# A change to a kernel

A Trainium2 kernel in Tile. Each change is traced through the code before it is run; then its result is given, and at the end why.

## The inputs

From the reference program:

~~~python
D_MODEL = 1024
BATCH = 1
SEQ = 1024
DEPTH = 2
GRID_W = 64
CTX_LEN = 256
N_MIXERS = 2
RET_HEADS = 4
RET_QK_DIM = D_MODEL // RET_HEADS
RET_V_DIM = 2 * D_MODEL // RET_HEADS
RET_CHUNK = 128
DECAY_EXP_FWD = 5.0
DECAY_EXP_BWD = 5.5
ROPE_BASE = 10000.0
CONV_WIDTH = 3
FFN_HIDDEN = -(-8 * D_MODEL // (3 * 256)) * 256
N_RET_LAYERS = (DEPTH + N_MIXERS - 1) // N_MIXERS
N_CONV_LAYERS = DEPTH // N_MIXERS
EPS = 1e-6
kernel_name = "hybrid_retention_shortconv_dit"
_drawn_inputs = setup_inputs
def setup_inputs(seed: int = 0) -> dict:
    key = jax.random.key(seed)
    ks = jax.random.split(key, 20)
    D, F = D_MODEL, FFN_HIDDEN
    nrm = jax.random.normal
    f32 = jnp.float32
    return {
        "x": nrm(ks[0], (BATCH, SEQ, D), f32),
        "c": nrm(ks[1], (BATCH, D), f32),
        "ctx": nrm(ks[2], (BATCH, CTX_LEN, D), f32),
        "c_ctx": nrm(ks[3], (D,), f32),
        "ada_w": nrm(ks[4], (DEPTH, D, 6 * D), f32) * (0.5 * D ** -0.5),
        "ada_b": nrm(ks[5], (DEPTH, 6 * D), f32) * 0.02,
        "norm_mix": 1.0 + 0.02 * nrm(ks[6], (DEPTH, D), f32),
        "norm_ffn": 1.0 + 0.02 * nrm(ks[7], (DEPTH, D), f32),
        "ret_w_qkvg": nrm(ks[8], (N_RET_LAYERS, D, 6 * D), f32) * D ** -0.5,
        "ret_w_o": nrm(ks[9], (N_RET_LAYERS, 2 * D, D), f32) * (2 * D) ** -0.5,
        "conv_w_in": nrm(ks[10], (N_CONV_LAYERS, D, 3 * D), f32) * D ** -0.5,
        "conv_w": nrm(ks[11], (N_CONV_LAYERS, CONV_WIDTH, D), f32) * CONV_WIDTH ** -0.5,
        "conv_w_out": nrm(ks[12], (N_CONV_LAYERS, D, D), f32) * D ** -0.5,
        "ffn_w1": nrm(ks[13], (DEPTH, D, F), f32) * D ** -0.5,
        "ffn_w3": nrm(ks[14], (DEPTH, D, F), f32) * D ** -0.5,
        "ffn_w2": nrm(ks[15], (DEPTH, F, D), f32) * F ** -0.5,
        "final_norm": 1.0 + 0.02 * nrm(ks[16], (D,), f32),
    }
def setup_inputs(seed=0):
    import zlib
    import numpy as np
    out = dict(_drawn_inputs(seed))
    spreads = {}
    factors = {'norm_mix': 3.885, 'norm_ffn': 6.457, 'final_norm': 2.85}
    for name, (base, spread) in spreads.items():
        noise = np.random.default_rng([zlib.crc32(name.encode()), seed]).standard_normal(out[name].shape)
        drawn = base * np.exp(spread * noise) if base else spread * noise
        out[name] = __import__('jax').numpy.asarray(drawn.astype(out[name].dtype))
    for name, factor in factors.items():
        out[name] = (out[name] * factor).astype(out[name].dtype)
    return out
~~~

## The kernel

This version passes the check below. Parts that the changes do not touch are left out, as marked.

~~~python
from collections import deque
from contextlib import ExitStack
import numpy as np
import concourse.bass as bass
import concourse.tile as tile
from concourse import mybir
from concourse._compat import with_exitstack
from concourse.masks import make_identity
F32 = mybir.dt.float32
F32R = mybir.dt.float32r
I32 = mybir.dt.int32
AF = mybir.ActivationFunctionType
ALU = mybir.AluOpType
P = 128
D = 1024
T = 1024
CTX = 256
TB = 512
NTB = T // TB
KT = D // P
HEADS = 4
DK = 256
DV = 512
NCH = T // P
NCX = CTX // P
FH = 2816
FT = FH // P
EPS = 1e-6
OT = HEADS * DV // P
ADA = ((0, 2), (0, 4), (0, 3), (0, 5), (1, 1), (1, 0), (1, 2), (1, 4), (1, 3), (1, 5))
C_ADAB = 0
C_NMIX = 96
C_NFFN = 112
C_FIN = 128
C_CONV = 136
N_COLS = 160
N_UNITS = 38
N_EXTRA = 6
N_TILES = 12
W_AHEAD = 8
G_AHEAD = 3
ADA_EARLY = 42
@with_exitstack
def hybrid_kernel(ctx: ExitStack, tc: tile.TileContext, a: dict):
    nc = tc.nc
    const = ctx.enter_context(tc.tile_pool(name="const", bufs=1))
    up = ctx.enter_context(tc.tile_pool(name="up", bufs=N_UNITS))
    tp = ctx.enter_context(tc.tile_pool(name="tp", bufs=N_TILES))
    sm = ctx.enter_context(tc.tile_pool(name="sm", bufs=4))
    dr = ctx.enter_context(tc.tile_pool(name="dr", bufs=1, space=bass.MemoryType.DRAM))
    pp = ctx.enter_context(
        tc.tile_pool(name="pp", bufs=8, space=bass.MemoryType.PSUM, reuse_waits="tile")
    )
    def unit():
        return up.tile([P, 2, 512], F32R, tag="u", name="u")
    def raw():
        return up.tile([P, 1024], F32, tag="u", name="raw")
    def ttile():
        return tp.tile([P, 512], F32, tag="t", name="tt")
    first_phase = ExitStack()
    extra = {"e": first_phase.enter_context(tc.tile_pool(name="ep", bufs=N_EXTRA))}
    def raw2():
        return extra["e"].tile([P, 1024], F32, tag="e", name="raw2")
    def next_phase():
        first_phase.close()
        extra["l"] = ctx.enter_context(tc.tile_pool(name="lp", bufs=2 * N_EXTRA))
    def ttile2():
        return extra["l"].tile([P, 512], F32, tag="l", name="t2")
    def bank():
        return pp.tile([P, 512], F32, tag="p", name="ps")
    cols = const.tile([P, N_COLS], F32, name="cols")
    nc.sync.dma_start(cols, a["cols"])
    cc = const.tile([P, KT, 2], F32, name="cc")
    nc.sync.dma_start(cc, a["cc"])
    sc = const.tile([P, KT, 2], F32, name="sc")
    nc.scalar.activation(sc, cc, AF.Silu)
    ident = const.tile([P, P], F32, name="ident")
    make_identity(nc, ident)
    ones = const.tile([P, P], F32, name="ones")
    nc.vector.memset(ones, 1.0)
    hooks = deque()
    def nothing():
        pass
    def unit_done(n=1):
        for _ in range(n):
            if hooks:
                work = hooks.popleft()
                work()
                if work is nothing:
                    return
    def flush():
        while hooks:
            hooks.popleft()()
    def split(dst_hi, dst_lo, src, eng=None):
        nc.scalar.copy(dst_hi, src)
        (eng or nc.vector).tensor_sub(dst_lo, src, dst_hi.bitcast(F32))
    def mm3(ps, w_hi, w_lo, x_hi, x_lo, first, last, group=True):
        kw = {} if group else {"skip_group_check": True}
        nc.tensor.matmul(ps, w_hi, x_lo, start=first, stop=False, **kw)
        nc.tensor.matmul(ps, w_lo, x_hi, start=False, stop=False, **kw)
        nc.tensor.matmul(ps, w_hi, x_hi, start=False, stop=last, **kw)
    def rsqrt(dst, v, n):
        s = sm.tile([P, 8], I32, tag="rs_i", name="rs_i")
# ... lines 104 to 109 left out
        for _ in range(3):
            u = sm.tile([P, 8], F32, tag="rs_u", name="rs_u")
# ... lines 112 to 118 left out
    def to_scale(s, gain):
        nc.vector.scalar_tensor_tensor(s, s, 1.0, gain, op0=ALU.add, op1=ALU.mult)
    def ada_raw(b):
        out = []
        for half in range(2):
            r = raw()
            nc.sync.dma_start(r, a["ada_w"][b, :, half * 1024 : (half + 1) * 1024])
            out += [r[:, k * 256 : (k + 1) * 256] for k in range(4)]
        return out
    mods = {k: const.tile([P, KT], F32, name=f"ada_{k[0]}_{k[1]}") for k in ADA}
    gains = {(0, 4): C_NFFN, (1, 1): C_NMIX + 8, (1, 4): C_NFFN + 8}
    c_row = const.tile([P, D], F32, name="c_row")
    ada_w, ada_sums = {}, {}
    def ada_load(t):
        if t < ADA_EARLY:
            r = raw()
            ada_w[t] = [r[:, :512], r[:, 512:]]
            nc.sync.dma_start(r, a["ada_t"][t])
        elif t < len(ADA) * KT:
            ada_w[t] = [ttile2(), ttile2()]
            for e in range(2):
                nc.sync.dma_start(ada_w[t][e], a["ada_t"][t][:, e * 512 : (e + 1) * 512])
    def ada_start():
        nc.sync.dma_start(c_row, a["c_row"].to_broadcast([P, D]))
        nc.scalar.activation(c_row, c_row, AF.Silu)
        ada_load(0)
        ada_load(1)
    def ada_next():
# ... lines 147 to 153 left out
        if ct == 0:
            ada_sums[i, n] = sm.tile([P, 2, KT], F32, tag="ada", name="ada")
# ... lines 156 to 169 left out
    def until(ready):
        while not ready():
            hooks.popleft()()
    def urgent(work):
        hooks.extendleft(reversed(work))
    def ada_both(i, chunk, mid=nothing):
# ... lines 176 to 194 left out
        out = const.tile([P, KT, 2], F32, name=f"adab_{i}_{chunk}")
# ... lines 196 to 200 left out
        return out
    def sq_add(acc, h, first, n=512, eng=nc.vector):
        if first:
            nc.scalar.activation(acc[:, :n], h, AF.Square)
        else:
            s = ttile()
            nc.scalar.activation(s[:, :n], h, AF.Square)
            eng.tensor_tensor(acc[:, :n], acc[:, :n], s[:, :n], op=ALU.add)
    def rstd(acc, nb, ps):
        for j in range(nb):
            nc.tensor.matmul(
                ps[:, j : j + 1], acc[:, j * P : (j + 1) * P], ones[:, 0:1],
                start=True, stop=True,
            )
        v = sm.tile([P, 8], F32, tag="rs_v", name="rs_v")
        nc.vector.tensor_scalar(
            v[:, :nb], ps[:, :nb], 1.0 / D, EPS, op0=ALU.mult, op1=ALU.add
        )
        y = sm.tile([P, 8], F32, tag="rs_y", name="rs_y")
        rsqrt(y[:, :nb], v[:, :nb], nb)
        return y
    def rstd_diag(acc, n):
        nb = n // P
        y = rstd(acc, nb, bank())
        dg = ttile()
        for j in range(nb):
            nc.vector.tensor_scalar(
                dg[:, j * P : (j + 1) * P], ident, y[:, j : j + 1], None, op0=ALU.mult
            )
        return dg
    def spread(dg, n):
        rb = bank()
        nc.tensor.matmul(rb[:, :n], ones, dg[:, :n], start=True, stop=True)
        return rb
    def modulated(dst_hi, dst_lo, h, s, sh, rb, n, eng=None):
        nc.vector.scalar_tensor_tensor(
            h, h, s, rb[:, :n], op0=ALU.mult, op1=ALU.mult
        )
        if eng is None:
            nc.scalar.activation(dst_hi, h, AF.Identity, bias=sh)
            nc.vector.scalar_tensor_tensor(
                dst_lo, h, sh, dst_hi.bitcast(F32), op0=ALU.add, op1=ALU.subtract
            )
        else:
            nc.scalar.activation(h, h, AF.Identity, bias=sh)
            split(dst_hi, dst_lo, h, eng)
    def load_raw(src, nk, alloc=raw):
        out = []
        for j in range(2):
            r = alloc()
            nc.sync.dma_start(r[:, : nk * P], src[:, j * nk * P : (j + 1) * nk * P])
            out.append(r)
        return out
# ... lines 254 to 256 left out
        def part(j, kt, n):
            if room[1] == 4:
                room[:] = unit(), 0
            u, used = room
            s = slice(used * P, (used + n) * P)
            split(u[:, 0, s], u[:, 1, s], raws[j][:, kt * P : (kt + n) * P])
            for k in range(n):
                c = slice((used + k) * P, (used + k + 1) * P)
                out[kt + k, j] = (u[:, 0, c], u[:, 1, c])
            room[1] += n
# ... lines 267 to 277 left out
    def load_pair(src, nk):
        out = {}
        for step in pair_steps(out, src, nk):
            step()
        return out
    def grouped(steps, n):
        def run(i):
            for step in steps[i : i + n]:
                step()
        return [lambda i=i: run(i) for i in range(0, len(steps), n)]
    def product(xs, w, nk, tb, j):
        ps = bank()
        for kt in range(nk):
            x = xs[kt, tb]
            mm3(ps, *w[kt, j], x[:, 0], x[:, 1], kt == 0, kt == nk - 1)
        return ps
    def linear(xs, nk, blocks, order, pops):
        ws = {}
        def weights(n):
            if n < len(blocks) and n not in ws:
                src = blocks[n][0]
                ws[n] = src if isinstance(src, dict) else load_pair(src, nk)
        weights(0)
        for tb in order:
# ... lines 302 to 308 left out
    def in_parts(src):
        u = unit()
        split(u[:, 0], u[:, 1], src)
        return u
    S_X = {1: (0, 0), 2: (1, 0), 3: (1, 1)}
    S_ALL = range(1, 8)
    S_AHEAD = 4
    def x_parts(xc, n, kt, t):
        u = unit()
        split(u[:, 0], u[:, 1], t)
        xc[n][kt] = u
    def x_sums(xc, b, kt):
        x11, x12, x21, x22 = (b[kt + 4 * i, j] for i in range(2) for j in range(2))
        def step(n, dst, p, q):
            nc.vector.tensor_sub(dst, p, q)
            x_parts(xc, n, kt, dst)
        def seven():
            nc.vector.tensor_sub(x21, x21, x12)
            step(7, x12, x12, x11)
# ... lines 328 to 332 left out
        }
    def winograd(xc, blocks, tail, alloc=raw, order=(0, 1), also=nothing):
        seq = [(0, 2), (0, 1)]
        for p in range(len(blocks)):
# ... lines 337 to 339 left out
        def load(p, j):
            if p < len(blocks):
                r = alloc()
                nc.sync.dma_start(r, blocks[p][0][:, j * 1024 : (j + 1) * 1024])
                raws[p] = [*raws.get(p, ()), r[:, :512], r[:, 512:]]
# ... lines 345 to 365 left out
        def loads():
            load(0, 0)
            load(0, 1)
        ahead = [loads] + [lambda i=i: weight(i) for i in range(S_AHEAD)]
        return ahead, lambda: winograd_products(xc, blocks, tail, seq, ws, weight, order, also)
    def winograd_products(xc, blocks, tail, seq, ws, weight, order, also):
        banks, m = {}, {}
        for i, (p, n) in enumerate(seq):
# ... lines 374 to 409 left out
    def spilled(name, *counts, shape=(P, 512)):
        if not counts:
            return dr.tile(list(shape), F32, name=name)
        return [spilled(f"{name}_{i}", *counts[1:], shape=shape) for i in range(counts[0])]
# ... lines 414 to 422 left out
    def piece(src):
        out = []
        for e in range(2):
            r = raw2()
            nc.sync.dma_start(r, src[:, e * 1024 : (e + 1) * 1024])
            out += [r[:, :512], r[:, 512:]]
        return out
# ... lines 430 to 433 left out
    acc = ttile()
    for kt, h in enumerate(ch):
# ... lines 436 to 442 left out
    def ctx_load(n):
        if n < 2 * len(ctx_blocks):
            c_raws[n] = piece(ctx_blocks[n // 2][n % 2])
    def ctx_weight(b, kt):
        if b < len(ctx_blocks):
            c_ws[b, kt] = in_parts(c_raws[2 * b + kt // 4][kt % 4])
    def middle():
        rb = spread(box["dg"], CTX)
        for kt, h in enumerate(ch):
            nc.vector.scalar_tensor_tensor(
                h, h, s1[:, kt, 1:2], rb[:, :CTX], op0=ALU.mult, op1=ALU.mult
            )
        ctx_load(0)
        ctx_load(1)
        for kt in range(4):
            ctx_weight(0, kt)
    sh1 = ada_both(0, 0, middle)
    ac = {}
    for kt, h in enumerate(ch):
# ... lines 462 to 472 left out
    def load_x(tb):
        for kt in range(KT):
            nc.sync.dma_start(xt[kt, tb], a["xT"][kt, tb])
    def x_hooks(tb):
        box = {}
        def sq(k2):
            if k2 == 0:
                box["acc"] = ttile()
            for kt in (2 * k2, 2 * k2 + 1):
                sq_add(box["acc"], xt[kt, tb], kt == 0, TB, nc.gpsimd)
        def diag():
            box["dg"] = rstd_diag(box["acc"], TB)
        def mod(k2):
            if k2 == 0:
                box["rb"] = spread(box["dg"], TB)
            for kt in (2 * k2, 2 * k2 + 1):
                h = xt[kt, tb]
                nc.vector.scalar_tensor_tensor(
                    h, h, s1[:, kt, 0:1], box["rb"], op0=ALU.mult, op1=ALU.mult
                )
                nc.scalar.activation(h, h, AF.Identity, bias=sh1[:, kt, 0:1])
# ... lines 494 to 498 left out
    def x_operand(n, kt):
        if n in S_X:
            i, j = S_X[n]
            x_parts(xc, n, kt, xt[kt + 4 * i, j])
            return
        if kt not in x_made:
            x_made[kt] = x_sums(xc, xt, kt)
        x_made[kt][n]()
    def operand_hooks(n):
        return [lambda kt=kt: x_operand(n, kt) for kt in range(4)]
    kdec = const.tile([P, HEADS, NCH + NCX, 2], F32, name="kdec")
    nc.scalar.dma_start(kdec, a["kdec"])
    odec = const.tile([P, HEADS, 2], F32, name="odec")
# ... lines 512 to 518 left out
    ss = [sm.tile([P, NCH], F32, name=f"ss{h}", bufs=1) for h in range(HEADS)]
    ys = [sm.tile([P, NCH], F32, name=f"ys{h}", bufs=1) for h in range(HEADS)]
    def chunk(n, d):
        return NCH + n if n < NCX else (n - NCX if d == 0 else NCH + NCX - 1 - n)
    def get(key, src):
        if key not in loaded:
            t = ttile2() if key[0] in roomy else ttile()
            nc.sync.dma_start(t, src)
            loaded[key] = t
    def load_update(h, n, d):
        c = chunk(n, d)
        get(("k", h, c // 2, d), k_d[h][c // 2])
        get(("v", h, c), v_d[h][c])
    def load_read(h, n, d):
        c = chunk(n, d)
        for m in range(2):
            get(("q", h, c // 4, m), q_d[h][m][c // 4])
        if d == 0:
            get(("s", h, c // 4), s_d[h][c // 4])
            get(("v", h, c), v_d[h][c])
    def value(h, c):
        if (h, c) not in vs:
            v = loaded["v", h, c]
            t = unit()
            nc.scalar.copy(t[:, 0], v)
            nc.gpsimd.tensor_sub(t[:, 1], v, t[:, 0].bitcast(F32))
            vs[h, c] = t
    def prepare_update(h, n, d):
        c = chunk(n, d)
        k = loaded["k", h, c // 2, d][:, (c % 2) * DK : (c % 2 + 1) * DK]
        kd = kdec[:, h, c, d : d + 1]
        pool, tag = (up, "u") if h == 0 and n <= NCX else (tp, "t")
        t = pool.tile([P, 2, DK], F32R, tag=tag, name="kh")
        nc.scalar.activation(t[:, 0], k, AF.Copy, scale=kd)
        nc.vector.scalar_tensor_tensor(
            t[:, 1], k, kd, t[:, 0].bitcast(F32), op0=ALU.mult, op1=ALU.subtract
        )
        kh[h, n, d] = t
        value(h, c)
    def prepare_read(h, n, d):
        if d == 0:
            value(h, chunk(n, d))
    def prepare_queries(h, n, d):
        c = chunk(n, d)
        if (h, c // 4) not in qh:
            qh[h, c // 4] = []
            for m in range(2):
                t = unit()
                split(t[:, 0], t[:, 1], loaded["q", h, c // 4, m])
                qh[h, c // 4].append(t)
        if d == 0 and (h, c // 4) not in sh:
            t = unit()
            split(t[:, 0], t[:, 1], loaded["s", h, c // 4])
            sh[h, c // 4] = t
    def update(h, n, d):
        c = chunk(n, d)
        if n == 0:
            st[d] = [bank(), bank()]
        v, k = vs[h, c], kh[h, n, d]
        for m in range(2):
            mm3(
                st[d][m], k[:, 0, m * P : (m + 1) * P], k[:, 1, m * P : (m + 1) * P],
                v[:, 0], v[:, 1], n == 0, True, n == 0,
            )
        if n >= NCX - 1:
            f = float(np.exp((n - NCX + 1) * P * lg[h][d]))
            s_hl[d] = []
            for m in range(2):
                s = unit()
                nc.scalar.activation(s[:, 0], st[d][m], AF.Copy, scale=f)
                nc.vector.scalar_tensor_tensor(
                    s[:, 1], st[d][m], f, s[:, 0].bitcast(F32),
                    op0=ALU.mult, op1=ALU.subtract,
                )
                s_hl[d].append(s)
# ... lines 594 to 596 left out
        t0 = slice((c % 4) * P, (c % 4 + 1) * P)
# ... lines 598 to 615 left out
        nc.scalar.activation(sq, o, AF.Square, accum_out=ss[h][:, c : c + 1])
    def rms(h):
        vv = sm.tile([P, 8], F32, tag="rs_v", name="rs_v")
        nc.vector.tensor_scalar(vv, ss[h], 1.0 / DV, EPS, op0=ALU.mult, op1=ALU.add)
        rsqrt(ys[h], vv, NCH)
    def gate(h, c):
        if c < NCH:
            gt = ttile()
            nc.sync.dma_start(gt, g_d[h][c])
            gates[h, c] = gt
# ... lines 626 to 639 left out
    def o_finish():
        while o_late:
            o_late.pop()()
# ... lines 643 to 651 left out
        def part(*k):
            return o_parts[p, *k, c4 // 2]
        def store(dst, src):
            if c4 % 2:
                nc.gpsimd.dma_start(dst[:, c4 - 1 : c4 + 1].rearrange("p c x -> p (c x)"), src)
# ... lines 657 to 681 left out
    def ahead(i, on_read, on_update, d):
        if i < len(seq):
            if seq[i][0] is not None:
                on_read(*seq[i][0], d)
            for u in seq[i][1]:
                on_update(*u, d)
    roomy = ["v", "k"]
    def start():
        for i in range(3):
            for d in range(2):
                ahead(i, load_read, load_update, d)
        for d in range(2):
            ahead(0, prepare_read, prepare_update, d)
        roomy.remove("k")
    def no_update(h, n, d):
        pass
    def ctx_out(b, t, ps):
        out = ttile()
        nc.scalar.copy(out, ps)
        if b >= 2:
            nc.scalar.dma_start(v_d[b - 2][NCH + t], out)
            return
        for e in range(2):
            nc.scalar.dma_start(
                k_d[2 * b + e][NCH // 2][:, t * DK : (t + 1) * DK], out[:, e * DK : (e + 1) * DK]
            )
# ... lines 708 to 711 left out
        for kt in range(4, KT):
# ... lines 713 to 729 left out
    T_ORDER = (2, 1, 5, 6, 7, 4, 3)
    T_PIECE = {2: ("12",), 1: ("11",), 5: ("21", "22")}
# ... lines 732 to 734 left out
        def load_piece(p, name):
            raws[p, name] = piece(blocks[p][0][int(name[0]) - 1, int(name[1]) - 1])
        def load(i):
            if i < len(seq):
                p, n = seq[i]
                for name in T_PIECE.get(n, ()):
                    load_piece(p, name)
            if 2 <= i < len(seq) + 2 and seq[i - 2][1] == 6:
                load_piece(seq[i - 2][0], "12")
# ... lines 744 to 760 left out
        def loads():
            load(0)
            load(1)
        ahead = [loads] + [lambda kt=kt: weight(0, kt) for kt in range(4)]
        return ahead, lambda at={}: by_tokens_products(blocks, seq, ws, load, weight, at)
    def by_tokens_products(blocks, seq, ws, load, weight, at):
        banks, m = {}, {}
        for i, (p, n) in enumerate(seq):
            if i in at:
                at[i]()
            load(i + 2)
            until(lambda: len(xc[n]) == 4 and len(ws) >= 4)
            consume = blocks[p][1]
            w = [ws.pop((i, kt)) for kt in range(4)]
            for t in range(4):
                weight(i + 1, t)
                first = n in (1, 2, 5)
                where = {2: "b", 5: "c", 3: "c"}.get(n, "a"), t
                if first:
                    banks[where] = bank()
                ps = banks[where]
                for kt in range(4):
                    x = xc[n][kt][:, :, t * P : (t + 1) * P]
                    mm3(
                        ps, x[:, 0], x[:, 1], w[kt][:, 0], w[kt][:, 1],
                        first and kt == 0, kt == 3, False,
                    )
                if n in (2, 6, 7):
                    m[n, t] = ttile()
                    nc.scalar.copy(m[n, t], ps)
                if n in (1, 3):
                    r = m.pop((2 if n == 1 else 6, t))
                    nc.vector.tensor_add(r, r, ps)
                    consume(0, t if n == 1 else 4 + t, r, True)
                if n == 7:
                    r = m.pop((7, t))
                    nc.vector.tensor_add(r, r, banks["c", t])
                    consume(1, 4 + t, r, True)
                if n == 4:
                    consume(1, t, ps, False)
                unit_done()
                if t % 2:
                    blocks[p][2]()
    def turned(h, c0, k2):
        ps = bank()
        for e in range(2):
            for m in range(2):
                o = e * DK + m * P
                nc.tensor.transpose(ps[:, o : o + P], k2[m][:, e * P : (e + 1) * P], ident)
        t = ttile()
        nc.scalar.copy(t, ps)
        nc.scalar.dma_start(k_d[h][c0 // 2], t)
    def scores(h, tb, qs, ks):
        ps = bank()
        for c in range(4):
            o = c * P
# ... lines 817 to 822 left out
        nc.vector.tensor_tensor(
            t.rearrange("p (c i) -> p c i", c=4), ps.rearrange("p (c i) -> p c i", c=4),
            mask[:, h].unsqueeze(1).to_broadcast([P, 4, P]), op=ALU.mult,
        )
        nc.scalar.dma_start(s_d[h][tb], t)
    rope = {}
    def load_rope():
        rope["t"] = [raw(), raw()]
        for e in range(2):
            nc.scalar.dma_start(rope["t"][e], a["rope"][:, e])
        mask_t = ttile()
        nc.scalar.dma_start(mask_t, a["mask"])
        rope["mask"] = mask_t.rearrange("p (h i) -> p h i", h=HEADS)
    def rotary(alloc, done):
        early = {}
        def consume(j, tb, ps, own):
            if tb not in early:
                early[tb] = ps
                return
            cos, sin = (r[:, tb * TB : (tb + 1) * TB] for r in rope["t"])
            x = early.pop(tb)
            first, other = (sin, cos) if j == 0 else (cos, sin)
            r, c = alloc(), ttile()
            out = [r[:, :TB], r[:, TB:]]
            nc.gpsimd.tensor_tensor(out[0], x, first, op=ALU.mult)
            nc.gpsimd.tensor_tensor(x, x, other, op=ALU.mult)
            nc.vector.tensor_tensor(c, ps, sin if j else cos, op=ALU.mult)
            nc.vector.tensor_tensor(out[1], ps, cos if j else sin, op=ALU.mult)
            def sums():
                if j:
                    nc.vector.tensor_sub(out[0], out[0], c)
                else:
                    nc.vector.tensor_sub(out[0], c, out[0])
                nc.vector.tensor_add(out[1], out[1], x)
                done(tb, out)
            urgent([nothing, sums])
# ... lines 859 to 861 left out
        def queries(tb, out):
            qs[tb] = out
            for m in range(2):
                nc.scalar.dma_start(q_d[h][m][tb], out[m])
        def keys(tb, ks):
            def both():
                for e in range(2):
                    turned(h, tb * 4 + e * 2, [k[:, e * 2 * P : (e + 1) * 2 * P] for k in ks])
            hooks.extend([lambda: scores(h, tb, qs[tb], ks), both])
# ... lines 871 to 874 left out
    def valued(p):
        def consume(j, c, ps, own):
            t = ps
            if not own:
                t = ttile()
                nc.scalar.copy(t, ps)
            nc.scalar.dma_start(v_d[2 * p + j][c], t)
        return consume
    def gated(p):
        def consume(j, c, ps, own):
            t = ps if own else ttile()
            nc.scalar.activation(t, ps, AF.Silu)
            nc.scalar.dma_start(g_d[2 * p + j][c], t)
        return consume
# ... lines 889 to 901 left out
    g_ahead, g_products = by_tokens([(a["w_g"][p], gated(p), ada_next) for p in range(2)])
    last = 2 * len(T_ORDER) - 1
    def close():
        next_phase()
        start()
    ctx_layer(v_ahead)
    hooks.append(ada_start)
    v_products({last - 1: load_rope, last: lambda: urgent(qk_ahead)})
    mask = rope["mask"]
    qk_products()
    rope.clear()
    g_products({last: close})
    H = {}
    D_OUT = {1: (0, 0), 5: (1, 1), 6: (0, 1), 3: (0, 1), 7: (1, 1), 2: (0, 0), 4: (1, 0)}
    D_AHEAD = 3
    D_LOADS = 3
    D_FIRST = (1, 5, 6)
    def down(src, nh, w, gate, residual, order, consume, then=(), last=False):
        seq = [(n, i) for n in (1, 5, 6, 3, 7, 4, 2) for i in range(nh)]
        wr, ws, xl, xs, accs = {}, {}, {}, {}, {}
        def w_load(k, half):
            if k not in wr:
                wr[k] = raw()
            c = slice(half * 512, (half + 1) * 512)
            nc.sync.dma_start(wr[k][:, c], w[k][:, c])
        def w_add(i):
            nc.gpsimd.dma_start(wr[i][:, 512:], w[nh + i][:, 512:], accum_op=ALU.add)
        loaded = [0]
        def x_loads(end, must=False):
            while loaded[0] < min(end, len(seq)):
                m = loaded[0]
                if src(*seq[m]) is None:
                    if not must:
                        return
                    until(lambda: src(*seq[m]) is not None)
                xl[m] = ttile()
                dst, x = xl[m], src(*seq[m])
                if len(x.shape) == 3:
                    dst = dst.rearrange("p (c t) -> p c t", c=4)
                nc.sync.dma_start(dst, x)
                loaded[0] += 1
        def operands(m):
            x_loads(m + 1, True)
            x_loads(m + 1 + D_LOADS)
            if m >= len(seq):
                return
            n, i = seq[m]
            xs[m] = in_parts(xl.pop(m))
            wa, wc = wr[i][:, :512], wr[i][:, 512:]
            if n != 1:
                wb, wd = wr[nh + i][:, :512], wr[nh + i][:, 512:]
            if n == 6:
                nc.vector.tensor_sub(wc, wc, wa)
            if n in (3, 7):
                t = ttile()
                nc.vector.tensor_sub(t, wb if n == 3 else wd, wc)
            else:
                t = wa if n == 1 else {5: wc, 6: wc, 2: wb, 4: wd}[n]
            ws[m] = in_parts(t)
        def load_h():
            for kt in range(4, KT):
                H[kt, order[0]] = ttile2()
                nc.sync.dma_start(H[kt, order[0]], residual(kt, order[0]))
        def update(n, kt, tb, ps):
            g = gate[:, kt : kt + 1]
            if n in D_FIRST:
                h = H[kt, tb] = ttile() if n == 1 else ttile2()
                nc.scalar.activation(h, ps, AF.Copy, scale=g)
                nc.gpsimd.dma_start(h, residual(kt, tb), accum_op=ALU.add)
            else:
                h = H[kt, tb]
                nc.vector.scalar_tensor_tensor(h, ps, g, h, op0=ALU.mult, op1=ALU.add)
        def norm_steps(tb):
            box = {}
            def diag():
                box["dg"] = rstd_diag(accs[tb], TB)
            def bank_of(i, step):
                if i == 0:
                    box["rb"] = spread(box["dg"], TB)
                step(box["rb"])
            return [diag, nothing] + [lambda i=i, f=f: bank_of(i, f) for i, f in enumerate(consume(tb))]
        def complete(kt, tb):
            h = H[kt, tb]
            new = tb not in accs
            if new:
                accs[tb] = ttile()
            sq_add(accs[tb], h, new)
            if not last:
                nc.scalar.dma_start(h_d[kt][tb], h)
        ahead = [lambda i=i: w_load(i, 0) for i in range(nh)]
        ahead[3:3] = [lambda: x_loads(D_LOADS)]
        ahead += [lambda m=m: operands(m) for m in range(D_AHEAD)]
        def step(ps, c, w, x, first, end):
            k = slice(c * P, (c + 1) * P)
            mm3(ps, w[:, 0, k], w[:, 1, k], x[:, 0], x[:, 1], first, end, False)
        def run():
            banks, kept = {}, []
            def finished(n, c, ps):
                j, r = D_OUT[n]
                kt, tb = 4 * j + c, order[r]
                update(n, kt, tb, ps)
                if n in (3, 7, 2, 4):
                    complete(kt, tb)
            for m, (n, i) in enumerate(seq):
                which = "A" if n in (1, 6, 7, 4) else "B"
                if i == 0:
                    if n == 7:
                        load_h()
                    if n == 5:
                        until(lambda: src(2, nh - 1) is not None)
                    if n in (1, 5, 2):
                        banks[which] = [bank() for _ in range(4)]
                    if n == 4:
                        hooks.extend(then[:1])
                        hooks.extend(norm_steps(order[1]))
                        hooks.extend(then[1:])
                    if n == 2 and last:
                        hooks.extend(
                            f for kt in range(4, KT)
                            for f in (lambda kt=kt: result_tile(kt), lambda kt=kt: result_turn(kt))
                        )
                if n == 1:
                    w_load(i, 1)
                    w_load(nh + i, 1)
                    w_add(i)
                if n == 6:
                    w_load(nh + i, 0)
                until(lambda: m in ws)
                operands(m + D_AHEAD)
                w, x = ws.pop(m), xs.pop(m)
                held = last and n == 2
                if held:
                    kept.append((w, x))
                for c in range(3 if held else 4):
                    step(banks[which][c], c, w, x, n in (1, 5, 2) and i == 0, i == nh - 1)
                if i == nh - 1:
                    for c in range(3 if held else 4):
                        finished(n, c, banks[which][c])
                unit_done(2 if n in (1, 2, 4) or nh == 4 else 1)
            if last:
                flush()
                for kt in range(3):
                    result_tile(kt)
                for i, (w, x) in enumerate(kept):
                    step(banks["B"][3], 3, w, x, i == 0, i == nh - 1)
                    if i >= nh - 6 and i % 2:
                        result_turn((i - nh + 6) // 2, range(3))
                finished(2, 3, banks["B"][3])
                result_tile(3)
                result_turn(3, range(3))
                result_end(accs[order[0]])
            else:
                hooks.extend(norm_steps(order[0]))
        return ahead, run
    def h_of(kt, tb):
        return h_d[kt][tb]
    def x_steps(n_pairs):
        parts, have = {}, set()
        def put(n, pr, t):
            (nc.scalar if n < 4 else nc.gpsimd).dma_start(x_d[n - 1][pr], t)
            have.add((n, pr))
        def take(pr, i, j, t):
            parts[pr, i, j] = t
            if (i, j) != (0, 1):
                put({(0, 0): 1, (1, 0): 2, (1, 1): 3}[i, j], pr, t)
            if all((pr, i, j) in parts for i in range(2) for j in range(2)):
                x11, x12, x21, x22 = (parts.pop((pr, i, j)) for i in range(2) for j in range(2))
                t2, t4 = [], []
                def one():
                    nc.vector.tensor_sub(x12, x12, x11)
                    put(5, pr, x12)
                    t2.append(ttile2())
                    nc.vector.tensor_sub(t2[0], x22, x12)
                    put(6, pr, t2[0])
                def two():
                    nc.vector.tensor_sub(x11, t2[0], x11)
                    put(7, pr, x11)
                    t4.append(ttile2())
                    nc.vector.tensor_sub(t4[0], x21, t2[0])
                    put(4, pr, t4[0])
                hooks.extend([nothing] * (4 if pr == 0 else 0) + [one, two])
        return take, lambda n, pr: x_d[n - 1][pr] if (n, pr) in have else None
    def modulator(xs, s, sh):
        def one(kt, tb, rb):
            x = unit()
            modulated(
                x[:, 0], x[:, 1], H[kt, tb], s[:, kt : kt + 1], sh[:, kt : kt + 1], rb, TB,
                nc.vector,
            )
            xs[kt, tb] = x
        return lambda tb: [lambda rb, kt=kt: one(kt, tb, rb) for kt in range(KT)]
    def up_layer(xs, w_plain, blocks, n_plain, tail, order, also=nothing):
        tiles = {(kt, r): H[kt, tb] for kt in range(KT) for r, tb in enumerate(order)}
        xc = {n: {} for n in S_ALL}
        sums = [x_sums(xc, tiles, kt) for kt in range(4)]
        ahead, products = winograd(
            xc, blocks[n_plain:], (7, lambda: hooks.extend(tail)), raw, order, also
        )
        hooks.extend(ahead[:3])
# ... lines 1101 to 1103 left out
        plain = [(w_plain, blocks[0][1])] + blocks[1:n_plain]
        linear(xs, KT, plain, order, 4)
        for n, (i, j) in S_X.items():
            xc[n].update({kt: xs[kt + 4 * i, order[j]] for kt in range(4)})
        products()
        flush()
    def ffn(i, xs, w_plain, consume, order, then=(), last=False):
        sv = {}
        take, src = x_steps(FT // 2)
        def pair(pr):
            def act(j, tb, ps, own):
                t = ps if own else ttile()
                nc.scalar.activation(t, ps, AF.Silu)
                sv[pr, j, tb] = t
            def mul(j, tb, ps, own):
                t = sv.pop((pr, j, tb))
                nc.vector.tensor_tensor(t, t, ps, op=ALU.mult)
                take(pr, j, order.index(tb), t)
            return [(a["w1"][i, pr], act), (a["w3"][i, pr], mul)]
        count = iter(range(10**6))
        def also():
            n = next(count)
            if i == 0 and n == 12:
                ada_load(ADA_EARLY)
                ada_load(ADA_EARLY + 1)
            elif n > 12 and n % 3 == 0:
                ada_next()
        ahead, run = down(
            src, FT // 2, a["w2"][i], mods[i, 5], h_of, order, consume, then, last
        )
        blocks = [x for pr in range(FT // 2) for x in pair(pr)]
        up_layer(xs, w_plain, blocks, 2, grouped(ahead, 3), order, also)
        run()
    def result(tb):
        def one(kt, rb):
            t = ttile()
            nc.vector.scalar_tensor_tensor(
                t, H[kt, tb], cols[:, C_FIN + kt : C_FIN + kt + 1], rb,
                op0=ALU.mult, op1=ALU.mult,
            )
            nc.sync.dma_start(a["outT"][kt * P : (kt + 1) * P], t)
        return [lambda rb, kt=kt: one(kt, rb) for kt in range(KT)]
    r_tiles, r_banks = {}, {}
    half = KT // 2
    def result_turn(kt, tts=range(4)):
        for tt in tts:
            k = tt, kt // half
            if k not in r_banks:
                r_banks[k] = bank()
            o = kt % half * P
            nc.tensor.transpose(
                r_banks[k][:, o : o + P], r_tiles[kt][:, tt * P : (tt + 1) * P], ident
            )
    def result_tile(kt):
        r_tiles[kt] = ttile()
        nc.scalar.activation(
            r_tiles[kt], H[kt, 1], AF.Copy, scale=cols[:, C_FIN + kt : C_FIN + kt + 1]
        )
    def result_end(acc):
        ps = r_banks[3, 0] = bank()
        y = rstd(acc, 4, ps)
        for kt in range(4):
            result_turn(kt, (3,))
        for e in (1, 0):
            for tt in range(4):
                r = ttile()
                ps = r_banks[tt, e]
                if tt % 2:
                    nc.scalar.activation(r, ps, AF.Copy, scale=y[:, tt : tt + 1])
                else:
                    nc.vector.tensor_scalar(r, ps, y[:, tt : tt + 1], None, op0=ALU.mult)
                nc.sync.dma_start(a["out"][tt * P : (tt + 1) * P, e * 512 : (e + 1) * 512], r)
    o_ready = set()
    def o_src(n, i):
        p, b = i // 4, i % 4
        k, tb = S_X.get(n, (0 if n == 5 else 1, 0))
        if 2 * p + k not in o_ready:
            return None
        src = og_d[2 * p + k][tb] if n in S_X else os_d[{5: 0, 6: 1, 7: 2, 4: 3}[n]][p]
        return src[:, :, b * P : (b + 1) * P]
    fx, w_plain = {}, {}
    o_ahead, o_run = down(
        o_src, OT // 2, a["w_o"], mods[0, 2], lambda kt, tb: a["xT"][kt, tb], (0, 1),
        modulator(fx, mods[0, 4], mods[0, 3]),
        grouped(pair_steps(w_plain, a["w1"][0, 0], KT), 2),
    )
    for i, (r, _) in enumerate(seq):
        for d in range(2):
            ahead(i, read, update, d)
            ahead(i + 1, prepare_read, prepare_update, d)
            ahead(i + 2, prepare_queries, no_update, d)
            ahead(i + 3, load_read, load_update, d)
            unit_done(2 if i > 2 * NCH else 1)
            if i == len(seq) - W_AHEAD and d == 0:
                hooks.extend(grouped(o_ahead, 4))
        if r is not None and r[1] == steps - 1:
            h = r[0]
            rms(h)
# ... lines 1202 to 1212 left out
    def conv_tap(k, ft):
        o = C_CONV + k * 8 + ft
        return cols[:, o : o + 1]
    cx = {}
    def conv_blocks(pr):
        def gates_c(j, tb, ps, own):
            t = ps
            if not own:
                t = ttile()
                nc.scalar.copy(t, ps)
            cx[pr, j, tb] = t
        def gated_x(j, tb, ps, own):
            t = cx[pr, j, tb]
            nc.vector.tensor_tensor(t, t, ps, op=ALU.mult)
        held = []
        def conv(j, tb, ps, own):
            if (j, tb) == (0, 0):
                held.append(ps)
                return
            if held:
                conv_one(0, 0, held.pop())
            conv_one(j, tb, ps)
        def conv_one(j, tb, ps):
            ft = pr + 4 * j
            y = ttile()
            x, other = cx[pr, j, tb], cx[pr, j, 1 - tb]
            nc.scalar.activation(y, x, AF.Copy, scale=conv_tap(1, ft))
            pieces = [(0, y[:, 1:], x[:, : TB - 1]), (2, y[:, : TB - 1], x[:, 1:])]
            if tb == 0:
                pieces.append((2, y[:, TB - 1 :], other[:, :1]))
            else:
                pieces.append((0, y[:, :1], other[:, TB - 1 :]))
            for k, dst, src in pieces:
                nc.vector.scalar_tensor_tensor(
                    dst, src, conv_tap(k, ft), dst, op0=ALU.mult, op1=ALU.add
                )
            nc.vector.tensor_tensor(y, y, ps, op=ALU.mult)
            take(pr, j, tb, y)
        return [
# ... lines 1252 to 1265 left out
def _constants():
# ... lines 1267 to 1269 left out
    ang = np.concatenate(
        [pos.astype(np.float32)[None] * freqs[:, None] for pos in (tok // 64, tok % 64)]
    ).astype(np.float64)
    rope = np.stack([np.cos(ang), np.sin(ang)], axis=1)
    h = np.arange(HEADS)
    lf = np.log1p(-np.exp2(-5.0 - h)).astype(np.float32).astype(np.float64)
    lb = np.log1p(-np.exp2(-5.5 - h)).astype(np.float32).astype(np.float64)
    scale = DK**-0.5
    p = np.arange(P)
    kdec = np.zeros((P, HEADS, NCH + NCX, 2), np.float64)
    for c in range(NCH):
        i = (c * P + p)[:, None]
        kdec[:, :, c, 0] = np.exp(-(i + 1) * lf) * scale
        kdec[:, :, c, 1] = np.exp((i - T) * lb) * scale
    for c in range(NCX):
        i = (c * P + p)[:, None]
        kdec[:, :, NCH + c, 0] = np.exp((CTX - 1 - i) * lf) * scale
        kdec[:, :, NCH + c, 1] = np.exp(i * lb) * scale
    odec = np.stack([np.exp((p[:, None] + 1) * lf), np.exp((P - p[:, None]) * lb)], axis=2)
    j, i = p[:, None, None], p[None, None, :]
    both = np.where(j < i, 1.0, np.where(j == i, 2.0, np.exp((j - i) * (lf + lb)[None, :, None])))
    mask = both * np.exp(-(j + 1) * lf[None, :, None]) * scale
    return {
        "rope": rope.astype(np.float32),
# ... lines 1294 to 1297 left out
def _blocks(w, nk):
    return w.reshape(nk, P, -1, 2, P).transpose(2, 1, 3, 0, 4).reshape(-1, P, nk * 256)
def _col(v):
    return v.reshape(-1, KT, P).transpose(2, 0, 1).reshape(P, -1)
def _layout(i):
# ... lines 1303 to 1306 left out
    def pieces(x):
        x = x.reshape(2, 4, P, -1, 2, 512).transpose(3, 4, 0, 2, 1, 5)
        return x.reshape(-1, 2, 2, P, 2048)
    def rows(w):
        return w.reshape(-1, P, w.shape[-1])
    def paired(w):
        x = w.reshape(D, 2, -1, P).transpose(0, 2, 1, 3).reshape(D, -1)
        return _blocks(x, KT)
    heads = i["ret_w_o"][0].reshape(HEADS, DV, D)
    arrays = {
        "xT": i["x"][0].reshape(NTB, TB, KT, P).transpose(2, 0, 3, 1),
        "cxT": i["ctx"][0].reshape(CTX, KT // 2, 2, P).transpose(1, 3, 2, 0)
        .reshape(KT // 2, P, 2 * CTX),
        "cc": np.stack([_col(i["c"][0]), _col(i["c_ctx"])], axis=2),
        "cols": np.concatenate(
            [_col(i["ada_b"]), _col(i["norm_mix"]), _col(i["norm_ffn"]), _col(i["final_norm"]),
             _col(i["conv_w"][0])], axis=1,
# ... lines 1324 to 1343 left out
def kernel(**inputs):
# ... lines 1345 to 1349 left out
    for name, v in given.items():
        arrays[f"in_{name}"] = v
        aps[name] = nc.dram_tensor(
            f"in_{name}", v.shape, mybir.dt.from_np(v.dtype), kind="ExternalInput"
        ).ap()
    aps["outT"] = nc.dram_tensor("out_T", (D, TB), F32, kind="ExternalOutput").ap()
    aps["out"] = nc.dram_tensor("out", (T - TB, D), F32, kind="ExternalOutput").ap()
# ... lines 1357 to 1362 left out
~~~

## The check

Each version is built for the chip and then run in the instruction-level simulator with its race detector on. The run must end, and the outputs must be finite and agree with the reference within bounds. A version can fail by a data race, a semaphore race, a deadlock, NaN or inf, wrong values, a read of memory that it has not written, or a refusal by the build. The simulator fills memory that was never written with NaN and refuses most reads of bytes that still belong to an earlier tile. Tile gives a tile its slot at its first write; tiles of one tag take their slots in the order in which the code first writes them, while other ready work may be reordered; a deadlock over slots is found when the kernel is built. The race detector takes semaphore waits and drains, with what follows from them, as order. Queue order serves between TensorE's matmuls and transposes, except in the row-tile case below; on another engine it does not order a compute instruction's write after an earlier compute instruction's read, whatever the distance. It also counts as data races, when nothing orders them, two engines on one PSUM bank and 32-partition quadrant, reads included; two matmuls from different row tiles of one tiling mode into one bank and quadrant; and two Pool instructions in which different Q7 cores both read or both write the same 16 partitions, the cores being counted from each operand's start partition. A wait on an engine's compute instruction covers its earlier compute instructions. Most reads of SBUF or PSUM bytes last written under another tensor's name are refused, padding included.

## Change 1, to the kernel above

~~~diff
--- before.py
+++ after.py
@@ -914,6 +914,8 @@
     H = {}
     D_OUT = {1: (0, 0), 5: (1, 1), 6: (0, 1), 3: (0, 1), 7: (1, 1), 2: (0, 0), 4: (1, 0)}
     D_AHEAD = 3
+    TOKENS = slice(0, TB)
+    LATER = slice(0, TB // 2), slice(TB // 2, TB)
     D_LOADS = 3
     D_FIRST = (1, 5, 6)
     def down(src, nh, w, gate, residual, order, consume, then=(), last=False):
@@ -962,14 +964,14 @@
             for kt in range(4, KT):
                 H[kt, order[0]] = ttile2()
                 nc.sync.dma_start(H[kt, order[0]], residual(kt, order[0]))
-        def update(n, kt, tb, ps):
+        def update(n, kt, tb, ps, t):
             g = gate[:, kt : kt + 1]
             if n in D_FIRST:
                 h = H[kt, tb] = ttile() if n == 1 else ttile2()
                 nc.scalar.activation(h, ps, AF.Copy, scale=g)
                 nc.gpsimd.dma_start(h, residual(kt, tb), accum_op=ALU.add)
             else:
-                h = H[kt, tb]
+                h, ps = H[kt, tb][:, t], ps[:, t]
                 nc.vector.scalar_tensor_tensor(h, ps, g, h, op0=ALU.mult, op1=ALU.add)
         def norm_steps(tb):
             box = {}
@@ -980,28 +982,31 @@
                     box["rb"] = spread(box["dg"], TB)
                 step(box["rb"])
             return [diag, nothing] + [lambda i=i, f=f: bank_of(i, f) for i, f in enumerate(consume(tb))]
-        def complete(kt, tb):
+        def complete(kt, tb, t):
             h = H[kt, tb]
-            new = tb not in accs
-            if new:
+            if tb not in accs:
                 accs[tb] = ttile()
-            sq_add(accs[tb], h, new)
+                nc.scalar.activation(accs[tb], h, AF.Square)
+            else:
+                sq_add(accs[tb][:, t], h[:, t], False, t.stop - t.start)
             if not last:
                 nc.scalar.dma_start(h_d[kt][tb], h)
         ahead = [lambda i=i: w_load(i, 0) for i in range(nh)]
         ahead[3:3] = [lambda: x_loads(D_LOADS)]
         ahead += [lambda m=m: operands(m) for m in range(D_AHEAD)]
-        def step(ps, c, w, x, first, end):
+        def step(ps, c, w, x, t, first, end):
             k = slice(c * P, (c + 1) * P)
-            mm3(ps, w[:, 0, k], w[:, 1, k], x[:, 0], x[:, 1], first, end, False)
+            mm3(ps[:, t], w[:, 0, k], w[:, 1, k], x[:, 0, t], x[:, 1, t], first, end, False)
         def run():
             banks, kept = {}, []
-            def finished(n, c, ps):
+            def finished(n, c, ps, t):
                 j, r = D_OUT[n]
                 kt, tb = 4 * j + c, order[r]
-                update(n, kt, tb, ps)
+                update(n, kt, tb, ps, t)
                 if n in (3, 7, 2, 4):
-                    complete(kt, tb)
+                    complete(kt, tb, t)
+                if last and n in (2, 4):
+                    result_tile(kt, t)
             for m, (n, i) in enumerate(seq):
                 which = "A" if n in (1, 6, 7, 4) else "B"
                 if i == 0:
@@ -1017,8 +1022,7 @@
                         hooks.extend(then[1:])
                     if n == 2 and last:
                         hooks.extend(
-                            f for kt in range(4, KT)
-                            for f in (lambda kt=kt: result_tile(kt), lambda kt=kt: result_turn(kt))
+                            lambda kt=kt: result_turn(kt, LATER[0]) for kt in range(4, KT)
                         )
                 if n == 1:
                     w_load(i, 1)
@@ -1029,27 +1033,38 @@
                 until(lambda: m in ws)
                 operands(m + D_AHEAD)
                 w, x = ws.pop(m), xs.pop(m)
-                held = last and n == 2
-                if held:
+                t = TOKENS
+                if last and n == 2:
                     kept.append((w, x))
-                for c in range(3 if held else 4):
-                    step(banks[which][c], c, w, x, n in (1, 5, 2) and i == 0, i == nh - 1)
+                    t = LATER[0]
+                for c in range(4):
+                    step(banks[which][c], c, w, x, t, n in (1, 5, 2) and i == 0, i == nh - 1)
                 if i == nh - 1:
-                    for c in range(3 if held else 4):
-                        finished(n, c, banks[which][c])
+                    for c in range(4):
+                        finished(n, c, banks[which][c], t)
                 unit_done(2 if n in (1, 2, 4) or nh == 4 else 1)
             if last:
                 flush()
-                for kt in range(3):
-                    result_tile(kt)
-                for i, (w, x) in enumerate(kept):
-                    step(banks["B"][3], 3, w, x, i == 0, i == nh - 1)
-                    if i >= nh - 6 and i % 2:
-                        result_turn((i - nh + 6) // 2, range(3))
-                finished(2, 3, banks["B"][3])
-                result_tile(3)
-                result_turn(3, range(3))
-                result_end(accs[order[0]])
+                acc = accs[order[0]]
+                for c in range(4):
+                    ps = bank()
+                    for i, (w, x) in enumerate(kept):
+                        step(ps, c, w, x, LATER[1], i == 0, i == nh - 1)
+                    finished(2, c, ps, LATER[1])
+                    if c == 0:
+                        for kt in range(4):
+                            result_turn(kt, LATER[0])
+                        y = result_norm(acc, LATER[0])
+                    if c == 1:
+                        result_end(y, LATER[0])
+                        for kt in range(4, KT):
+                            result_turn(kt, LATER[1])
+                    if c > 1:
+                        result_turn(c - 2, LATER[1])
+                y = result_norm(acc, LATER[1])
+                for c in (2, 3):
+                    result_turn(c, LATER[1])
+                result_end(y, LATER[1])
             else:
                 hooks.extend(norm_steps(order[0]))
         return ahead, run
@@ -1145,8 +1160,8 @@
         return [lambda rb, kt=kt: one(kt, rb) for kt in range(KT)]
     r_tiles, r_banks = {}, {}
     half = KT // 2
-    def result_turn(kt, tts=range(4)):
-        for tt in tts:
+    def result_turn(kt, t):
+        for tt in range(t.start // P, t.stop // P):
             k = tt, kt // half
             if k not in r_banks:
                 r_banks[k] = bank()
@@ -1154,24 +1169,25 @@
             nc.tensor.transpose(
                 r_banks[k][:, o : o + P], r_tiles[kt][:, tt * P : (tt + 1) * P], ident
             )
-    def result_tile(kt):
-        r_tiles[kt] = ttile()
+    def result_tile(kt, t):
+        if kt not in r_tiles:
+            r_tiles[kt] = ttile()
         nc.scalar.activation(
-            r_tiles[kt], H[kt, 1], AF.Copy, scale=cols[:, C_FIN + kt : C_FIN + kt + 1]
+            r_tiles[kt][:, t], H[kt, 1][:, t], AF.Copy,
+            scale=cols[:, C_FIN + kt : C_FIN + kt + 1],
         )
-    def result_end(acc):
-        ps = r_banks[3, 0] = bank()
-        y = rstd(acc, 4, ps)
-        for kt in range(4):
-            result_turn(kt, (3,))
+    def result_norm(acc, t):
+        return rstd(acc[:, t], (t.stop - t.start) // P, bank())
+    def result_end(y, t):
+        t0 = t.start // P
         for e in (1, 0):
-            for tt in range(4):
+            for tt in range(t0, t.stop // P):
                 r = ttile()
-                ps = r_banks[tt, e]
+                ps, f = r_banks.pop((tt, e)), y[:, tt - t0 : tt - t0 + 1]
                 if tt % 2:
-                    nc.scalar.activation(r, ps, AF.Copy, scale=y[:, tt : tt + 1])
+                    nc.scalar.activation(r, ps, AF.Copy, scale=f)
                 else:
-                    nc.vector.tensor_scalar(r, ps, y[:, tt : tt + 1], None, op0=ALU.mult)
+                    nc.vector.tensor_scalar(r, ps, f, None, op0=ALU.mult)
                 nc.sync.dma_start(a["out"][tt * P : (tt + 1) * P, e * 512 : (e + 1) * 512], r)
     o_ready = set()
     def o_src(n, i):
~~~

### Trace

1. The diff, hunk by hunk.
 - Constants: `TOKENS` is 0:512; `LATER` is 0:256 and 256:512.
 - `update` takes `t`; the non-first branch slices `H[kt, tb]` and `ps`.
 - `complete` takes `t`; it opens `accs` with a whole-tile Square, otherwise calls `sq_add` on a slice.
 - `step` slices `ps` and `x` by `t`; `finished` passes `t` and calls `result_tile(kt, t)` for n 2 and 4 of the last layer.
 - Hooks at n == 2: only `result_turn(kt, LATER[0])` for kt 4..7.
 - The n == 2 loop runs four outputs over columns 0:256; the tail runs four outputs over 256:512, each in a new `bank()`.
 - `result_turn`, `result_tile`, `result_norm`, `result_end` work on a token range. Tags touched: "p" (8 banks), "t" (12 slots), the `sm` tags.

2. Are the sliced operands legal and complete? For n == 2, `step` writes `ps[:, 0:256]` of `banks["B"][c]`, and `update` reads `ps[:, t]` with the same t. In the tail the fresh bank gets 256:512 and that range is read. `x[:, 0, t]` has 256 columns on both sides. The widths agree, and the operands remain SBUF into PSUM on TensorE, and PSUM with SBUF on VectorE.

3. Does a `start` on half a bank damage the other half? The Trainium skill's page "PSUM — Partial Sum Buffer" states that the first matmul of a group clears the written-bits of the whole 2 KiB bank in the quadrants it writes. The second half uses `ps = bank()`, a different tile, so no open sum of the first half shares its bank. Closed by that line.

4. Does `accs` start correctly? The order of n is 1, 5, 6, 3, 7, 4, 2. `accs[order[1]]` opens at n 3; `accs[order[0]]` opens at n 4, c = 0, with t = `TOKENS`, so all 512 columns are written. At n 2 the key exists, and `sq_add(accs[tb][:, t], ...)` adds one half at a time. Each kt adds each half once. Closed.

5. Which tiles hold slots of tag "t" at the end of n == 2? The pool is `tp`, `N_TILES = 12`.
 - `H[kt, tb] = ttile() if n == 1 else ttile2()`, with `D_OUT[1] = (0, 0)`: `H[0..3, order[0]]` are four tag-"t" tiles. `result_tile` reads `H[kt, 1]`, and `finished(2, ...)` writes `order[0]`, so these are the same tiles. The upper `H[4..7, order[0]]` come from `load_h`, `ttile2()`, another pool.
 - `accs[order[0]]`: one.
 - `r_tiles[4..7]`: four, first written in `finished(4, ...)` through `result_tile(kt, t)`.
 This is 4 + 1 + 4 = 9. The loads `xl` are all consumed by the last trip of n 2, since `operands` pops them and `x_loads` stops at `len(seq)`.

6. When do these nine end? `H[0..3]` are still written by `finished(2, c, ps, LATER[1])` in the tail. The accumulator is read by the last `result_norm(acc, LATER[1])`. `r_tiles[4..7]` are turned by the hooks for `LATER[0]` only; they are read again by `result_turn(kt, LATER[1])` under `if c == 1`. Before the change they were turned for all four token blocks by the hooks, and so released before `r_tiles[0..2]` were made. None of the nine can be released before the tail.

7. Now the last trip, i = 10 of nh = 11 (FT // 2), by hand. Each `finished(2, c, banks["B"][c], LATER[0])` does `update`, then `sq_add` with a `ttile()` scratch s, then `result_tile`, which makes `r_tiles[c]`.
 - c = 0: s takes slot 10 and is released after the add; `r_tiles[0]` stays. Live 10.
 - c = 1: s makes 11, then released; `r_tiles[1]` stays. Live 11.
 - c = 2: s makes 12, then released; `r_tiles[2]` stays. Live 12.
 - c = 3: s needs a thirteenth slot.
 `r_tiles[0..2]` cannot go either: their 256:512 half is written in the tail and turned there.

8. Can some later work free a slot while that s is waiting? The candidates go one by one.
 - `H[0]` ends with the tail's `sq_add` for c = 0, whose own scratch is a later first write of tag "t"; first writes of a tag keep code order, so it stands behind the blocked s. The same holds for `H[1..3]`.
 - `r_tiles[0..2]` end after the tail's turns of the second half, which read what follows the tail's updates. They also need the later banks discussed next.
 - The accumulator ends after the second `result_norm`, which needs the blocked add.
 - `r_tiles[4..7]` end after `result_turn(kt, LATER[1])`, which needs only data already present, so this is the one way out. Those transposes first write banks (2, 1) and (3, 1). Tag "p" also keeps code order, and before those banks come the bank of `result_norm(acc, LATER[0])`, then the c = 1 bank. The first write of the norm bank is the matmul `acc[:, j * P : (j + 1) * P]` in `rstd`, which reads the accumulator after the `sq_add` of c = 3. That add reads the blocked s.
 The cycle is: s of c = 3 waits for a slot of "t"; `r_tiles[4]` waits for bank (2, 1); that bank waits for the norm bank; the norm bank waits for the accumulator; the accumulator waits for s.

9. Could the count be one too high? The scratch s in `sq_add` is `s = ttile()` on the else branch, which n == 2 always takes. Even without s, `r_tiles[3]` would be tile thirteen, and `result_turn(3, LATER[0])` precedes the norm bank, so the same wait would arise. `raw`, `unit` and `ttile2` tiles are in other pools and give no slot.

10. The remaining places. Live banks: the four B banks end with their first-half updates, which need no new "t" slot; the r_banks are popped in `result_end` by the same keys (tt, e) that `result_turn` makes. `y[:, tt - t0 : ...]` has columns 0 and 1 written by `rstd` with nb = 2. The second half of each `r_tiles[kt]` is written by `finished(2, c, ps, LATER[1])` before its turn; kt 4..7 are written whole at n 4. Output rows 0..511 are each stored once per half-width. The lines left out (`up_layer`, `rsqrt` and others) do not enter the slot count.

11. Weighing: values, written bytes and PSUM groups close. The slot demand does not: thirteen tag-"t" tiles are needed at once in twelve slots, with every release behind the waiting write. This holds on every schedule that keeps first writes in code order. The forecast is a deadlock over slots, found when the kernel is built.

Verdict before the run: it deadlocks (chance of passing: 4 in 100).

### Result

The version deadlocked.

~~~text
DeadlockException: Deadlock detected!
Tile tt_21888 (needed by I-21889, InstActivation from kernel.py::207) is waiting for a slot of tag 't' of pool 'tp' (bufs=12); all of that tag's slots are held by tt_20343, tt_20346, tt_20349, tt_20352, tt_21643, tt_21645, tt_21651, tt_21657, tt_21663, tt_21873, tt_21879, tt_21885.
If the tiles on a line above must be live at the same time, raise bufs= for their tag or give some of them another tag.
  line 1373, in kernel: with tile.TileContext(nc) as tc:
~~~

## Trying a fix

Steps 7 and 8 found this fault. tt_21888 is the scratch of `sq_add` for c = 3. By creation order the holders fit `H[0..3]` (tt_20343 to tt_20352), the accumulator (tt_21643), `r_tiles[4..7]` (tt_21645 to tt_21663) and `r_tiles[0..2]` (tt_21873 to tt_21885).

~~~diff
--- before.py
+++ after.py
@@ -1172,5 +1172,5 @@
     def result_tile(kt, t):
         if kt not in r_tiles:
-            r_tiles[kt] = ttile()
+            r_tiles[kt] = ttile2()
         nc.scalar.activation(
             r_tiles[kt][:, t], H[kt, 1][:, t], AF.Copy,
~~~

Tag t then needs `H[0..3]`, the accumulator and one scratch, six of twelve. Tag l holds twelve `H` tiles in n 4, but the ten norm hooks release eight by its fifth trip; afterwards eight `r_tiles` fit beside at most four. The norm bank no longer waits on a blocked scratch, and live PSUM banks stay within eight. The risk is an l tile kept by a left-out line, or a hidden fault in the tail. Chance of passing: 88 in 100.

The patched version passed the check.

The pass confirms that twelve slots of each tag suffice once `r_tiles` is in `l`. It cures the fault for the check, though no chip ran it; both halves remain, and only room in `l` is given up. The six is the demand on `t` at the last trip of n == 2; `result_end` later adds its outputs. The fifth-trip release leans on the left-out last `ffn` call, likely with an empty `then` and `result` as `consume`.

## Why change 1 failed

The rule is the one stated with the check: tiles of one tag are first written in the order of the code, so a slot that is freed only behind a waiting first write never comes. In the passing kernel each hook's `result_turn(kt)` turned all four token blocks, and `flush()` ran before `result_tile` for 0 to 2, so `r_tiles[4..7]` could end first.

On a chip. The build stops while the instructions are being ordered, so no program exists and nothing reaches a chip.

The trace in hindsight. The forecast was right, and steps 5 to 8 decided it. Step 8, "`H[0]` ends with the tail's `sq_add` for c = 0", is false: `finished` calls `result_tile(kt, t)` after `complete`, and that reads `H[kt, 1]`; the conclusion stands. Step 9's "the same wait would arise" lacks support: `result_turn(3, LATER[0])` writes banks that `result_turn(0, LATER[0])` wrote first, so it need not hold back the norm bank's first write (not run). The first build stopped before any values were computed; the patched version passed, and it keeps the split sums and halved turns that steps 2 to 4 and 10 closed.

To carry over. When a change keeps a tile in use longer, as by splitting its last use and moving one half later, recount the live tiles of its tag at the peak, scratch included. If they exceed the slots, check whether every release stands behind the waiting first write, through the data, its own tag's order or another tag's.
